# A change to a kernel

A Trainium2 kernel in raw Bass. Each change is traced through the code before it is run; then its result is given, and at the end why.

## The inputs

From the reference program:

~~~python
D_MODEL = 1024
BATCH = 1
SEQ = 512
DEPTH = 1
DEC_BATCH = 8
DEC_SEQ = 8
PAST_LEN = 2048
PAGE_SIZE = 128
ROPE_THETA = 500000.0
EPS = 1e-6
H_A = 8
HKV_A = 2
DH_A = 64
ROT_A = DH_A // 4
H_IDX = 4
D_IDX = 64
ROT_IDX = D_IDX // 4
TOPK_MAX = 256
H_B = 8
DN_B = 64
DR_B = 32
DV_B = 64
D_CQ = 384
D_C = 256
PEER_HEADS = 8
N_KEYS = 128
N_EXPERTS = N_KEYS * N_KEYS
D_KEY = 128
PEER_TOPK = 16
Q_BLOCK = 128
PEER_BLOCK = 128
IN_WIDTHS = (H_A * DH_A, HKV_A * DH_A, HKV_A * DH_A, H_IDX * D_IDX, D_IDX, H_IDX, D_CQ, D_C, DR_B)
IN_OFFSETS = tuple(sum(IN_WIDTHS[:i + 1]) for i in range(len(IN_WIDTHS) - 1))
D_IN = sum(IN_WIDTHS)
D_MIX = H_A * DH_A + H_B * DV_B
kernel_name = "hymba_dsa_mla_peer_step"
_drawn_inputs = setup_inputs
def setup_inputs(seed: int = 0) -> dict:
    key = jax.random.key(seed)
    ks = jax.random.split(key, 32)
    f32 = jnp.float32
    n_pages = PAST_LEN // PAGE_SIZE
    n_used = DEC_BATCH * n_pages
    n_phys = n_used + max(1, n_used // 4)
    def nrm(k, shape, scale=1.0):
        return jax.random.normal(k, shape, f32) * scale
    def gain(k, d):
        return 1.0 + 0.05 * jax.random.normal(k, (d,), f32)
    page_table = jax.random.permutation(ks[7], n_phys)[:n_used].reshape(DEC_BATCH, n_pages).astype(jnp.int32)
    return {
        'x_prompt': nrm(ks[0], (BATCH, SEQ, D_MODEL)),
        'x_sample': nrm(ks[1], (DEC_BATCH, DEC_SEQ, D_MODEL)),
        'cache_a_k': nrm(ks[2], (n_phys, PAGE_SIZE, HKV_A, DH_A)),
        'cache_a_v': nrm(ks[3], (n_phys, PAGE_SIZE, HKV_A, DH_A)),
        'cache_a_kidx': nrm(ks[4], (n_phys, PAGE_SIZE, D_IDX)),
        'cache_b_ckv': nrm(ks[5], (n_phys, PAGE_SIZE, D_C)),
        'cache_b_kpe': nrm(ks[6], (n_phys, PAGE_SIZE, DR_B)),
        'page_table': page_table,
        'g_norm_mix': gain(ks[8], D_MODEL),
        'w_in': nrm(ks[9], (D_MODEL, D_IN), D_MODEL ** -0.5),
        'g_q_a': gain(ks[10], DH_A),
        'g_k_a': gain(ks[11], DH_A),
        'g_k_idx': gain(ks[12], D_IDX),
        'g_cq': gain(ks[13], D_CQ),
        'w_uq': nrm(ks[14], (D_CQ, H_B * (DN_B + DR_B)), D_CQ ** -0.5),
        'g_ckv': gain(ks[15], D_C),
        'w_uk': nrm(ks[16], (D_C, H_B * DN_B), D_C ** -0.5),
        'w_uv': nrm(ks[17], (D_C, H_B * DV_B), D_C ** -0.5),
        'g_q_b': gain(ks[18], DN_B + DR_B),
        'g_k_b': gain(ks[19], DN_B + DR_B),
        'w_out': nrm(ks[20], (D_MIX, D_MODEL), D_MIX ** -0.5),
        'g_norm_ffn': gain(ks[21], D_MODEL),
        'w_peer_q': nrm(ks[22], (D_MODEL, PEER_HEADS * D_KEY), D_MODEL ** -0.5),
        'peer_sub_keys': nrm(ks[23], (PEER_HEADS, 2, N_KEYS, D_KEY // 2), (D_KEY // 2) ** -0.5),
        'peer_u': nrm(ks[24], (N_EXPERTS, D_MODEL), D_MODEL ** -0.5),
        'peer_v': nrm(ks[25], (N_EXPERTS, D_MODEL), PEER_HEADS ** -0.5),
    }
def setup_inputs(seed=0):
    import zlib
    import numpy as np
    out = dict(_drawn_inputs(seed))
    spreads = {}
    factors = {'g_q_a': 3.614, 'g_cq': 3.957, 'g_q_b': 4.176, 'g_k_b': 3.906}
    for name, (base, spread) in spreads.items():
        noise = np.random.default_rng([zlib.crc32(name.encode()), seed]).standard_normal(out[name].shape)
        drawn = base * np.exp(spread * noise) if base else spread * noise
        out[name] = __import__('jax').numpy.asarray(drawn.astype(out[name].dtype))
    for name, factor in factors.items():
        out[name] = (out[name] * factor).astype(out[name].dtype)
    return out
~~~

## The kernel

This version passes the check below. Parts that the changes do not touch are left out, as marked.

~~~python
from contextlib import ExitStack
import concourse.bass as bass
from concourse import mybir
F32 = mybir.dt.float32
I32 = mybir.dt.int32
U32 = mybir.dt.uint32
ALU = mybir.AluOpType
ACT = mybir.ActivationFunctionType
AX = mybir.AxisListType.X
ds = bass.ds
P = 128
D = 1024
SEQ = 512
NB, NT = 8, 8
NTOK = NB * NT
PAST = 2048
PAGE = 128
NPG = PAST // PAGE
NPHYS = 160
HA, KVA, DH = 8, 2, 64
HI, DI = 4, 64
HB, DN, DR, DV = 8, 64, 32, 64
DQK = DN + DR
DCQ, DC = 384, 256
PH, NK, DK, TK = 8, 128, 128, 16
# ... lines 26 to 29 left out
NTILE = SEQ // P + 1
# ... lines 31 to 35 left out
G = HA // KVA
KTOP_P = min(256, SEQ // 4)
KTOP_S = min(256, (PAST + NT) // 4)
# ... lines 39 to 41 left out
def program(nc, a, o):
    ctx = ExitStack()
    with ctx:
# ... lines 45 to 102 left out
        work.at = qk_at
# ... lines 104 to 111 left out
        after = Region(KEPT_END, SIZE)
        w_out = after.view(KD, D)
        g_ffn = after.view(D)
        skT = after.view(PH, NK)
        iota16 = after.view(TK)
# ... lines 117 to 121 left out
        w_all = after.view(NB, HI * NT)
        PERS_END = after.at
        HBUF_AT = SIZE - 2 * D
        hbuf = Region(HBUF_AT, SIZE).view(2, D)
        att = Region(PERS_END, HBUF_AT)
        s_cur = att.view(2, SEQ)
# ... lines 128 to 134 stand in the diff
        w_diag = att.view(HI, NTOK)
        early = Region(OT_AT, att.at)
        ukT = early.view(4, DC)
        sk = early.view(PH * 2, DK // 2)
# ... lines 139 to 142 left out
        I_ROW_AT = late.at
        sel_s = late.view(NPG + 1, NTOK)
        oT_s = late.view(KD, P)
        i_row = Region(I_ROW_AT, late.at).view(PAST + NT)
        olT = late.view(2, HB, NTOK)
        experts = late.view(NTILE, P, dt=U32)
        gates = late.view(NTILE, P)
        acts = late.view(2, P)
        wts = late.view(2, P)
        accT = late.view(KD, P)
# ... lines 153 to 158 left out
        c_s = pages_of_c.view(NPG + 1, DC + 1)
        w_out_0 = Region(OT_AT, HBUF_AT).view(KD, SEQ)
        X_END = 14480
# ... lines 162 to 167 left out
        pe_s = mixer.view(NPG + 1, DR)
# ... lines 169 to 171 left out
        X = Region(0, X_END)
# ... lines 173 to 175 left out
        sv = X.view(PH, 2, TK)
        si = X.view(PH, 2, TK, dt=U32)
        sif = X.view(PH, 2, TK)
        SPK_AT = X.at
        s_pk = X.view(2 * PH, NK)
        cand = Region(SPK_AT, X_END).view(PH, TK * TK)
        hot = Region(SPK_AT, X_END).view(PH * TK, TK)
        cv = X.view(PH, TK)
        ci = X.view(PH, TK, dt=U32)
        ci2 = X.view(PH, TK, dt=U32)
        cif = X.view(2, PH, TK)
        esel = X.view(2, PH, TK)
        m_gate = X.view(PH)
        X = Region(0, X_END)
# ... lines 190 to 193 left out
        X = Region(0, X_END)
# ... lines 195 to 230 left out
        S = {n: sem(n) for n in (
# ... lines 232 to 238 left out
            "kidx_in0", "kidx_in1", "kidxT_made", "i_turned", "i_ready", "i_scored", "i_evac", "i_summed", "i_rows", "i_kept", "i_chosen", "i_back", "sel_made", "sel_kept",
# ... lines 240 to 244 left out
        def hold(eng, s, value):
            if value > 0:
                eng.wait_ge(s, value)
        def meet(eng, k):
            eng.drain()
            eng.sem_inc(all_here, 1)
            eng.wait_ge(all_here, 5 * k)
        NCONST = 16 * (12 + HA + KVA)
# ... lines 253 to 260 stand in the diff
        def tile_of(k):
            t = min(k // P, NTILE - 1)
            return t, k - t * P
        def fetch_u(k):
            return k + max(0, k - LAG)
        def fetch_v(m):
            return min(m + LAG + 1, NCOLS) + m
# ... lines 268 to 285 stand in the diff
            for name, first, last, marks in chain:
                assert first >= end, (name, first, end)
                end = last
                for j in range(marks):
                    plan[first + j * (last - first) // marks].append(name)
        def advance(k, parts):
            for name in plan[k]:
                if name in parts:
                    next(parts[name])
        def all_of(steps):
            for _ in steps:
                pass
        def over(parts):
            for name, part in parts.items():
                assert next(part, None) is None and sum(x.count(name) for x in plan) > 0, name
        def unit(n):
            blk, kind, i = UNITS[n]
            nk = (blk + 1) * P
            rows = slice(blk * P, nk)
# ... lines 305 to 310 left out
        def _(sp):
            sp.dma_start(ident[:], a["c_ident"]).then_inc(ident_in, 16)
            sp.dma_start(xall[:, 0:4, :], a["x_prompt"].rearrange("a (t p) d -> p (a t) d", p=P)).then_inc(x_in, 16)
            for half in range(2):
                sp.dma_start(xall[NTOK * half:NTOK * (half + 1), 4, :], a["x_sample"].rearrange("a t d -> (a t) d")).then_inc(x_in, 16)
# ... lines 316 to 327 left out
            sp.dma_start(g_ckv[:], row("g_ckv", DC)).then_inc(const_in, 16)
# ... lines 329 to 332 left out
            def store(t, dst):
                n = P if dst == "p" else NTOK
                for name, c0, w in (("a_k", OKA, 128), ("a_v", OVA, 128), ("a_kidx", OKI, DI), ("b_ckv", OCKV, DC), ("b_kpe", OKPE, DR)):
                    out = o[f"{dst}_{name}"]
                    rows = out[ds(t * P, P), :] if dst == "p" else out
                    sp.dma_start(rows, cur[0:n, c0:c0 + w]).then_inc(rows_out, 16)
            sp.sem_inc(rows_left, 1)
            with sp.Fori(0, NTILE - 1) as t:
# ... lines 341 to 343 left out
                sp.sem_inc(rows_left, 1)
# ... lines 345 to 347 left out
            sp.sem_inc(rows_left, 1)
            meet(sp, 1)
            def load_w_out(dst, c0, w):
                for k in range(KVA):
                    rows = a["w_out"][k * G * DH:(k + 1) * G * DH, c0:c0 + w].rearrange("(g d) n -> d g n", g=G)
                    sp.dma_start(dst[k * DH:(k + 1) * DH, 0:G, :], rows).then_inc(S["w_out_in"], 16)
# ... lines 354 to 359 left out
            sp.dma_start(iota16[:], a["c_iota16"]).then_inc(S["g_ffn_in"], 16)
# ... lines 361 to 382 left out
            def mixer_b(b):
                for q in range(NPG + 4):
                    yield
                    if q == NPG + 2 and b + 1 < NB:
# ... lines 387 to 390 left out
                for j in range(15):
                    if j in (10, 11, 12) and b + 1 < NB:
                        hold(sp, S["b_weighted"], 3 * b + j - 9)
# ... lines 394 to 401 stand in the diff
                yield
                for b in range(NB):
                    for j in range(MI):
                        if j == 4 and b + 2 < NB:
                            hold(sp, S["i_turned"], 4 * (b + 1))
                            load_kidx(b + 2)
                        yield
            def index_rows():
                for j in range(6):
                    if j == 5:
                        hold(sp, S["i_rows"], 5)
                        load_w_pq()
                    yield
            def a_init():
                hold(sp, S["a_made"], 1)
                load_k(0)
                yield
                load_v(0)
                yield
# ... lines 421 to 430 left out
            def latent():
                hold(sp, S["bo_kept"], NB)
                load_w_out(w_out_0, 0, SEQ)
                load_w_out(w_out_1, SEQ, SEQ)
                yield
                hold(sp, S["ao_kept"], NB)
                load_w_pq()
                yield
# ... lines 439 to 445 left out
            sp.wait_ge(S["b_made"], 1)
# ... lines 447 to 449 left out
            parts = {f"b{b}": mixer_b(b) for b in range(NB)}
# ... lines 451 to 453 left out
            for k in range(STEPS):
                advance(k, parts)
            over(parts)
            all_of(y_store(NTILE - 1))
            sp.wait_ge(S["y_out"], 16 * NTILE)
        @block.gpsimd
        def _(pool):
            meet(pool, 1)
            def fetch(f, table, t, n):
                r = f % NRING
                hold(pool, freed[r], f // NRING)
                pool.indirect_dma_start(ring[:, r, :], None, a[table], bass.IndirectOffsetOnAxis(ap=experts[:, t, n:n + 1], axis=0)).then_inc(landed[r], 16)
            pool.wait_ge(S["o_up"], 2 * 4)
            for k in range(NCOLS + LAG):
# ... lines 468 to 474 stand in the diff
        @block.scalar
        def _(act):
            sc = nc.scalar.activation
# ... lines 478 to 503 left out
            def project(t, following):
# ... lines 505 to 526 left out
                nc.scalar.activation(vb[:, ds(t, 1), :], ps[7][:].unsqueeze(1), ACT.Copy).then_inc(up_ready, 1)
# ... lines 528 to 547 left out
            for i in range(1, 4):
                act.wait_ge(S["idx_summed"], i)
                nk = (i + 1) * P
                for h in range(HI):
                    act.wait_ge(S["idx_scored"], HI * (i - 1) + h + 1)
                    sc(relus[:, h, 0:nk], ps[4 + h][:, 0:nk], ACT.Relu).then_inc(S["idx_relu"], 1)
            def prepare():
# ... lines 555 to 563 left out
                sc(q_pe[0:DR], qbT[DN:DQK, :, SAMP:SAMP + NTOK], ACT.Copy).then_inc(S["compact"], 1)
# ... lines 565 to 587 left out
            def norm(t, junk):
                hold(act, S["mixed"], 2 * t + 2)
                sc(junk, xall[:, t, :], ACT.Square, accum_out=stat[:, 40:41]).then_inc(S["f_sum"], 1)
# ... lines 591 to 593 left out
                sc(stat[:, 42:43], stat[:, 41:42], ACT.Sqrt).then_inc(S["f_root"], 1)
# ... lines 595 to 598 left out
            for n in range(NU):
# ... lines 600 to 604 left out
                def keep_p(m):
# ... lines 606 to 608 left out
                    sc(pT[:, m % 2, 0:w], ps[2 + m % 2][:, 0:w], ACT.Copy).then_inc(S["pT_ready"], 1)
# ... lines 610 to 619 left out
            def route(t, packed=False, started=False):
                if not started:
                    yield from norm(t, h2T[:].rearrange("p c k -> p (c k)"))
                yield
                act.wait_ge(S["h_turned"], t + 1)
                for j, bank in enumerate((3, 5)):
                    last = sc(h2T[:, 4 * j:4 * j + 4, :], ps[bank][:].rearrange("p (c k) -> p c k", c=4), ACT.Copy)
                last.then_inc(S["h2T"], 1)
                yield
                def keep_q(j, bank):
                    act.wait_ge(S["q_up"], 2 * t + j + 1)
# ... lines 631 to 637 stand in the diff
                    sc(s_pk[rows, x:x + 4, :], ps[bank][rows, :].rearrange("p (h k) -> p h k", h=4), ACT.Copy).then_inc(S["s_kept"], 1)
                for j in range(4):
                    yield
# ... lines 641 to 647 left out
                keep_s(1, 5)
                yield
                keep_s(2, 3)
# ... lines 651 to 666 stand in the diff
                    if 2 <= q <= NPG + 2:
                        n = n0 + q - 2
                        act.wait_ge(S["nope"], n + 1)
                        hold(act, S["reduced"], n - 1)
                        sc(sq_s[:, n % 2, :], ps[2][:], ACT.Square).then_inc(S["squared"], 1)
                    yield
                    if q <= NPG:
# ... lines 674 to 676 left out
                        sc(cT_s[:, n % 2, 0:2, :], ps[n % 2][:, 0:2 * P].rearrange("p (c k) -> p c k", c=2), ACT.Copy)
                        sc(cT_s[0:DR, n % 2, 2, :], ps[n % 2][0:DR, 2 * P:3 * P], ACT.Copy).then_inc(S["c_ready"], 1)
# ... lines 679 to 681 left out
                sc(norm_s[:], norm_s[:], ACT.Sqrt).then_inc(S["b_root"], 1)
# ... lines 683 to 685 left out
                sc(s_s[:], s_s[:], ACT.Exp, scale=DQK ** -0.5).then_inc(S["b_exped"], 1)
# ... lines 687 to 692 left out
            def index():
                yield
                yield
                act.wait_ge(S["kidxT_made"], 1)
                for b in range(NB):
                    for j in range(4):
                        yield
                        act.wait_ge(S["i_turned"], 4 * b + j + 1)
                        hold(act, S["i_scored"], b)
                        if j == 0:
                            sc(kidxT[0:DI, NPG, 0:NT], kiT_s[0:DI, b * NT:(b + 1) * NT], ACT.Copy)
                        sc(kidxT[0:DI, 4 * j:4 * j + 4, :], ps[3 + 2 * (j % 2)][0:DI, :].rearrange("p (g k) -> p g k", g=4), ACT.Copy).then_inc(S["i_ready"], 1)
                    for j in range(4):
                        yield
            def index_rows():
                for q in range(5):
                    yield
                    act.wait_ge(S["i_rows"], q + 1)
                    w = 4 * P if q < 4 else NT
                    sc(i_row[0:NTOK, 4 * P * q:4 * P * q + w], ps[3 + 2 * (q % 2)][0:NTOK, 0:w], ACT.Copy).then_inc(S["i_kept"], 1)
                yield
            def chosen_keys():
                yield
                yield
                act.wait_ge(S["i_back"], 2)
                sc(sel_s[:, 0:8, :], ps[3][:].rearrange("p (g t) -> p g t", g=8), ACT.Copy)
                sc(sel_s[:, 8:16, :], ps[5][:].rearrange("p (g t) -> p g t", g=8), ACT.Copy).then_inc(S["sel_kept"], 1)
                yield
                act.wait_ge(S["i_back"], 3)
                act.wait_ge(S["sel_made"], 1)
                sc(sel_s[0:NT, NPG, :], ps[3][0:NT, 0:NTOK], ACT.Copy).then_inc(S["sel_kept"], 1)
                yield
            def mixer_a(b):
# ... lines 726 to 732 left out
                for q, (g0, n) in enumerate(group_cols(NPG + 1, 4)):
# ... lines 734 to 737 left out
                    sc(kT_s[:, q % 2, 0:n, :], ps[3][:, 0:n * P].rearrange("p (g k) -> p g k", g=n), ACT.Copy).then_inc(S["k_ready"], 1)
# ... lines 739 to 742 left out
                sc(sa_s[:], sa_s[:], ACT.Exp, scale=DH ** -0.5).then_inc(S["a_exped"], 1)
# ... lines 744 to 746 left out
                for c in range(KVA):
                    r = slice(64 * c, 64 * c + 64)
                    last = sc(oT_s[r, 0:G, b * NT:(b + 1) * NT], ps[5][r, 32 * c:32 * c + 32].rearrange("p (g t) -> p g t", g=G), ACT.Copy)
                last.then_inc(S["ao_kept"], 1)
                yield
            def latent():
                yield
                act.wait_ge(S["v_lat"], 1)
                for j in range(4):
                    for c in range(2):
                        r = slice(64 * c, 64 * c + 64)
                        sc(oT_s[r, G + j, 0:NTOK], ps[3][r, P * j + 64 * c:P * j + 64 * c + 64], ACT.Copy)
                act.drain()
                sc(oT_s[:, :, NTOK:2 * NTOK], oT_s[:, :, 0:NTOK], ACT.Copy).then_inc(S["lat_kept"], 1)
                yield
# ... lines 762 to 769 stand in the diff
                hold(act, S["y_turned"], t)
                for j in range(2):
                    last = sc(accT[:, 4 * j:4 * j + 4, :], ps[6 + j][:].rearrange("p (c k) -> p c k", c=4), ACT.Copy)
                last.then_inc(S["accT"], 1)
            for k in range(STEPS):
                m = k - LAG
                if k % GRP == 1 and 1 < k <= NCOLS + 1:
                    j = k // GRP - 1
                    act.wait_ge(S["dotted"], j + 1)
                    t, n = tile_of(GRP * j)
                    sc(acts[:, t % 2, n:n + GRP], acts[:, t % 2, n:n + GRP], ACT.Gelu_apprx_tanh).then_inc(S["gelu"], 1)
                if 0 <= m < NCOLS:
                    t, n = tile_of(m)
                    if m % GRP == 0:
                        act.wait_ge(S["wts"], m // GRP + 1)
# ... lines 785 to 787 left out
                    sc(ring[:, r, :], ring[:, r, :], ACT.Copy, scale=wts[:, t % 2, n:n + 1]).then_inc(S["scaled_row"], 1)
# ... lines 789 to 793 left out
        def _(dve):
            v = nc.vector
            def settle():
                dve.drain()
# ... lines 798 to 812 left out
            def x_norm(t):
                hold(dve, x_sum, t + 1)
                v.tensor_scalar(stat[:, 1:2], stat[:, 0:1], 1.0 / D, EPS, ALU.mult, ALU.add).then_inc(x_mean, 1)
# ... lines 816 to 820 left out
            def project(t, following):
                hold(dve, tile_kept, t + 1)
                hold(dve, cur_ready, t + 1)
                at = 0
# ... lines 825 to 836 left out
                v.tensor_scalar(stat[:, 28:29], stat[:, 28:29], 1.0 / DC, EPS, ALU.mult, ALU.add).then_inc(cur_mean, 1)
# ... lines 838 to 840 left out
                heads = cur[:, 0:640].rearrange("p (h d) -> p h d", d=DH)
# ... lines 842 to 853 left out
                v.tensor_copy(kb[:, :, DN:DQK], cur[:, OKPE:OKPE + DR].unsqueeze(1).broadcast_to([P, HB, DR])).then_inc(cur_normed, 1)
# ... lines 855 to 866 left out
                v.tensor_scalar(stat[:, 32:48], stat[:, 32:48], 1.0 / DQK, EPS, ALU.mult, ALU.add).then_inc(up_mean, 1)
# ... lines 868 to 873 left out
                v.tensor_tensor(qb[:], qb[:], g_qk[:, 0:1, :].broadcast_to([P, HB, DQK]), ALU.mult).then_inc(up_normed, 1)
# ... lines 875 to 887 left out
            dve.sem_inc(S["idx_summed"], 1)
            rows = [sel[:, i - 1, 0:(i + 1) * P] for i in range(1, 4)]
            seen = [causal[:, 384 - i * P:384 - i * P + (i + 1) * P] for i in range(4)]
            for i in range(1, 4):
# ... lines 892 to 895 left out
                dve.sem_inc(S["idx_summed"], 1)
            def mix_add(t, banks):
                for j, bank in enumerate(banks):
                    dve.wait_ge(S["o_up"], 2 * t + j + 1)
                    x1 = xall[:, t, 512 * j:512 * j + 512]
                    v.tensor_tensor(x1, x1, ps[bank][:], ALU.add).then_inc(S["mixed"], 1)
            def norm(t):
                yield
                dve.wait_ge(S["f_sum"], t + 1)
                v.tensor_scalar(stat[:, 41:42], stat[:, 40:41], 1.0 / D, EPS, ALU.mult, ALU.add).then_inc(S["f_mean"], 1)
# ... lines 906 to 924 left out
            for n in range(NU):
# ... lines 926 to 940 left out
                if blk < 3:
                    v.match_replace(row_, stat[:, 8:16], row_, TAKEN)
                    if n % 16 == 15:
                        settle()
                        v.tensor_scalar(row_, row_, TAKEN, -NEG, ALU.is_equal, ALU.mult)
                        settle()
                        v.scalar_tensor_tensor(row_, row_, NEG, seen[blk + 1], ALU.add, ALU.add)
                if n == 26:
                    mix_add(0, (6, 7))
# ... lines 950 to 955 left out
            settle()
            out(NU - 1)
            def route(t):
# ... lines 959 to 965 stand in the diff
                    for x in range(n):
                        v.max(values(x)[:, 0:8], scores(x))
                        if x == half - 1:
# ... lines 969 to 971 left out
                    for x in range(n):
                        v.max_index(indices(x)[:, 0:8], values(x)[:, 0:8], scores(x))
                        if x == half - 1:
# ... lines 975 to 977 left out
                    for x in range(n):
                        v.match_replace(scores(x), values(x)[:, 0:8], scores(x), TAKEN)
                        if x == half - 1:
# ... lines 981 to 983 left out
                    for x in range(n):
                        v.max(values(x)[:, 8:16], scores(x))
                        if x == half - 1:
# ... lines 987 to 989 left out
                    for x in range(n):
                        v.max_index(indices(x)[:, 8:16], values(x)[:, 8:16], scores(x))
                        if x == half - 1:
# ... lines 993 to 1061 stand in the diff
                    if q == 0:
                        dve.wait_ge(S["pe_in"], 16 * (NPG + 1) * (b + 1))
                        v.tensor_tensor(pe_sq[:], pe_s[:], pe_s[:], ALU.mult).then_inc(S["pe_sq"], 1)
                        settle()
                        v.tensor_reduce(pe_norm[:], pe_sq[:], AX, ALU.add)
                        settle()
                    if q >= 3:
                        n = n0 + q - 3
                        dve.wait_ge(S["squared"], n + 1)
                        v.tensor_reduce(norm_s[:, q - 3, :], sq_s[:, n % 2, :].rearrange("p (h d) -> p h d", h=HB), AX, ALU.add).then_inc(S["reduced"], 1)
# ... lines 1072 to 1080 left out
                v.tensor_scalar(norm_s[:], norm_s[:], 1.0 / DQK, EPS, ALU.mult, ALU.add).then_inc(S["b_mean"], 1)
# ... lines 1082 to 1093 left out
                v.tensor_reduce(m_s[:], s_s[:].rearrange("p g c -> p c g"), AX, ALU.max).then_inc(S["bm_part"], 1)
# ... lines 1095 to 1103 left out
                v.tensor_tensor(s_s[:], s_s[:], ps[4][:, P:P + NTOK].unsqueeze(1).broadcast_to([P, NPG + 1, NTOK]), ALU.subtract).then_inc(S["b_centered"], 1)
# ... lines 1105 to 1109 left out
                v.tensor_scalar(o_s[0:NTOK, 0:DC], ps[4][0:NTOK, 0:DC], stat[0:NTOK, 21:22], None, ALU.mult).then_inc(S["bo_scaled"], 1)
# ... lines 1111 to 1113 left out
            def index():
                v.memset(kidxT[:, NPG, :], 0.0)
                settle()
                dve.sem_inc(S["kidxT_made"], 1)
                yield
                yield
                for b in range(NB):
                    for _ in range(6):
                        yield
                    dve.wait_ge(S["i_scored"], b + 1)
                    w = w_all[:, b:b + 1, :]
                    v.scalar_tensor_tensor(w_relu[:, 0:NPG, :], ps[3][:].rearrange("p (g x) -> p g x", g=NPG), 0.0, w.broadcast_to([P, NPG, HI * NT]), ALU.max, ALU.mult)
                    v.scalar_tensor_tensor(w_relu[:, NPG:, :], ps[5][:, 0:HI * NT].unsqueeze(1), 0.0, w, ALU.max, ALU.mult).then_inc(S["i_evac"], 1)
                    settle()
                    yield
                    v.tensor_reduce(i_all[:, :, b * NT:(b + 1) * NT], w_relu[:].rearrange("p g (h t) -> p g t h", h=HI), AX, ALU.add).then_inc(S["i_summed"], 1)
                    settle()
# ... lines 1131 to 1143 stand in the diff
                    v.match_replace(scores, stat[0:NTOK, 24:32], scores, TAKEN)
                    settle()
                    yield
            def chosen_keys():
                v.tensor_scalar(scores, scores, TAKEN, -NEG, ALU.is_equal, ALU.mult)
                settle()
                v.tensor_scalar(scores, scores, NEG, None, ALU.add)
                settle()
                v.tensor_tensor(news, news, new_rows[:], ALU.add).then_inc(S["i_chosen"], 1)
                yield
                yield
                dve.wait_ge(S["i_back"], 2)
                v.memset(sel_s[:, NPG, :], NEG).then_inc(S["sel_made"], 1)
                yield
                yield
            def a_init():
                dve.wait_ge(S["sel_kept"], 2)
                v.memset(k_s[:, NPG, :], 0.0)
                v.memset(v_s[:, NPG, :], 0.0)
                v.memset(q_blk[:], 0.0)
                settle()
                v.memset(v_s[:, :, P:P + 1], 1.0)
                settle()
                dve.sem_inc(S["a_made"], 1)
                yield
                yield
            def mixer_a(b):
                for j in range(12):
                    for i, (g0, g1) in enumerate(((0, 8), (8, 16), (16, 17))):
                        if j == (5, 9, 11)[i]:
# ... lines 1174 to 1176 left out
                            v.tensor_tensor(sa_s[:, g0:g1, :].rearrange("p g (h t) -> p g h t", h=HA),
                                            ps[5][:, 0:n * NTOK].rearrange("p (g h t) -> p g h t", g=n, h=HA), m, ALU.add).then_inc(S["a_evac"], 1)
                    yield
                settle()
                v.tensor_reduce(a_m[:], sa_s[:].rearrange("p g c -> p c g"), AX, ALU.max).then_inc(S["am_part"], 1)
# ... lines 1182 to 1190 left out
                v.tensor_tensor(sa_s[:], sa_s[:], ps[5][:, 0:NTOK].unsqueeze(1).broadcast_to([P, NPG + 1, NTOK]), ALU.subtract).then_inc(S["a_centered"], 1)
# ... lines 1192 to 1201 left out
            def mix_sample():
                yield
                yield
                yield
                mix_add(4, (3, 5))
                yield
            def y_add(t):
                yield
                dve.wait_ge(S["y_turned"], t + 1)
                for j, bank in enumerate((3, 5)):
                    n = P if t < NTILE - 1 else NTOK
                    x1 = xall[0:n, t, 512 * j:512 * j + 512]
                    last = v.tensor_tensor(x1, x1, ps[bank][0:n, :], ALU.add)
                last.then_inc(S["y_added"], 1)
                yield
                yield
# ... lines 1218 to 1226 stand in the diff
                    f = fetch_u(k)
                    r = f % NRING
                    dve.wait_ge(landed[r], 16 * (f // NRING + 1))
                    v.scalar_tensor_tensor(ring[:, r, :], ring[:, r, :], 1.0, hbuf[:, t % 2, :], ALU.mult, ALU.mult,
                                           accum_out=acts[:, t % 2, n:n + 1]).then_inc(freed[r], 1)
                    if k % GRP == GRP - 1:
                        settle()
                        dve.sem_inc(S["dotted"], 1)
                if k % GRP == 2 and 2 < k <= NCOLS + 2:
                    j = k // GRP - 1
                    t, n = tile_of(GRP * j)
                    dve.wait_ge(S["gelu"], j + 1)
                    v.tensor_tensor(wts[:, t % 2, n:n + GRP], acts[:, t % 2, n:n + GRP], gates[:, t, n:n + GRP], ALU.mult).then_inc(S["wts"], 1)
                advance(k, parts)
            over(parts)
            dve.wait_ge(S["accT"], NTILE)
            v.tensor_tensor(accT[:, :, 0:NTOK], accT[:, :, 0:NTOK], accT[:, :, NTOK:2 * NTOK], ALU.add).then_inc(S["accT_s"], 1)
            all_of(y_add(NTILE - 1))
        @block.tensor
        def _(pe):
# ... lines 1247 to 1391 left out
            def route(t, packed=False, started=False):
# ... lines 1393 to 1409 left out
                def score_keys(j, bank):
                    for x in range(4):
                        h, half = 4 * (j // 2) + x, j % 2
# ... lines 1413 to 1421 left out
                pe.wait_ge(S["s_kept"], 4 * t + 1)
                score_keys(2, 3)
                yield
                pe.wait_ge(S["s_kept"], 4 * t + 2)
# ... lines 1426 to 1432 left out
            def mixer_b(b):
                n0 = (NPG + 1) * b
                cols = slice(b * NT, (b + 1) * NT)
                for q in range(NPG + 4):
                    n = n0 + q
                    if q <= NPG:
# ... lines 1439 to 1448 left out
                        te.transpose(ps[n % 2][0:DR, 2 * P:3 * P], pe_s[:, q, :], ident[:]).then_inc(S["c_turned"], 1)
# ... lines 1450 to 1491 left out
            def index():
                yield
                yield
                for b in range(NB):
                    pe.wait_ge(S[f"kidx_in{b % 2}"], 16 * NPG * (b // 2 + 1))
                    hold(pe, S["i_evac"], b)
                    for q in range(4):
                        hold(pe, S["i_ready"], 4 * b + q - 1)
                        for g in range(4):
                            last = te.transpose(ps[3 + 2 * (q % 2)][0:DI, g * P:(g + 1) * P], kidx[b % 2][:, 4 * q + g, :], ident[:])
                        last.then_inc(S["i_turned"], 1)
                        yield
                    yield
                    pe.wait_ge(S["i_ready"], 4 * (b + 1))
                    q = qi_s[0:DI, :, b * NT:(b + 1) * NT]
                    for g in range(NPG + 1):
                        dst = (ps[3][:, g * 32:g * 32 + 32] if g < NPG else ps[5][:, 0:32]).rearrange("p (h t) -> p h t", h=HI)
                        last = te.matmul(dst, kidxT[0:DI, g, :], q, start=True, stop=True)
                    last.then_inc(S["i_scored"], 1)
                    yield
                    yield
                    yield
            def index_rows():
                pe.wait_ge(S["i_summed"], NB)
                for q, (g0, n) in enumerate(group_cols(NPG + 1, 4)):
                    hold(pe, S["i_kept"], q - 1)
                    for g in range(n):
                        last = te.transpose(ps[3 + 2 * (q % 2)][0:NTOK, g * P:(g + 1) * P], i_all[:, g0 + g, :], ident[:])
                    last.then_inc(S["i_rows"], 1)
                    yield
                yield
            def chosen_keys():
                yield
                pe.wait_ge(S["i_chosen"], 1)
                pe.wait_ge(S["s_kept"], 4 * 3)
                for q in range(2):
                    for g in range(8):
                        last = te.transpose(ps[3 + 2 * q][:, g * NTOK:(g + 1) * NTOK], i_row[0:NTOK, (8 * q + g) * P:(8 * q + g + 1) * P], ident[0:NTOK, 0:NTOK])
                    last.then_inc(S["i_back"], 1)
                yield
                pe.wait_ge(S["sel_kept"], 1)
                te.transpose(ps[3][0:NT, 0:NTOK], news_of(), ident[0:NTOK, 0:NTOK]).then_inc(S["i_back"], 1)
                yield
                yield
# ... lines 1536 to 1585 left out
            def latent():
                pe.wait_ge(S["bo_kept"], NB)
                pe.wait_ge(S["ao_kept"], NB)
                for j in range(4):
                    for c in range(2):
                        last = te.matmul(ps[3][:, j * P:(j + 1) * P], w_uv[:, c, j * P:(j + 1) * P], olT[:, c, 2 * j:2 * j + 2, :].rearrange("p h t -> p (h t)"), start=(c == 0), stop=(c == 1))
                last.then_inc(S["v_lat"], 1)
                yield
                yield
            def mix_sample():
                pe.wait_ge(S["lat_kept"], 1)
                for j, (bank, w) in enumerate(((3, w_out_0), (5, w_out_1))):
                    pe.wait_ge(S["w_out_in"], 48 * 3)
                    for c in range(KD):
                        last = te.matmul(ps[bank][:], oT_s[:, c, :], w[:, c, :], start=(c == 0), stop=(c == KD - 1))
                        if c == 3:
                            yield
                    last.then_inc(S["o_up"], 1)
                    yield
            def y_turn(t):
                n = P if t < NTILE - 1 else NTOK
                if t < NTILE - 1:
                    pe.wait_ge(S["accT"], t + 1)
                else:
                    pe.wait_ge(S["accT_s"], 1)
                hold(pe, S["y_added"], t)
                if t == 1:
                    pe.wait_ge(S["sel_kept"], 2)
                if t == 2:
                    pe.wait_ge(S["ao_kept"], NB - 2)
                for c in range(KD):
                    last = te.transpose(ps[3 + 2 * (c // 4)][0:n, (c % 4) * P:(c % 4 + 1) * P], accT[:, c, 0:n], ident[:])
                last.then_inc(S["y_turned"], 1)
                yield
                yield
                yield
            parts = {f"b{b}": mixer_b(b) for b in range(NB)}
            parts.update({f"a{b}": mixer_a(b) for b in range(NB)})
            parts.update({f"r{t}": route(t, packed=t == 4) for t in range(1, NTILE)})
            parts.update({f"y{t}": y_turn(t) for t in range(4)})
            parts.update(idx=index(), rows=index_rows(), sel=chosen_keys(), lat=latent(), mixS=mix_sample())
            for k in range(STEPS):
                m = k - LAG - 1
# ... lines 1629 to 1653 left out
def shape_constants():
# ... lines 1655 to 1659 left out
    def rope(n_rot):
        half = n_rot // 2
# ... lines 1662 to 1688 left out
~~~

## The check

Each version is built for the chip and then run in the instruction-level simulator with its race detector on. The run must end, and the outputs must be finite and agree with the reference within bounds. A version can fail by a data race, a semaphore race, a deadlock, NaN or inf, wrong values, a read of memory that it has not written, or a refusal by the build. The simulator fills memory that was never written with NaN and refuses most reads of bytes that still belong to an earlier tile. The race detector takes semaphore waits and drains, with what follows from them, as order. Queue order serves between TensorE's matmuls and transposes, except in the row-tile case below; on another engine it does not order a compute instruction's write after an earlier compute instruction's read, whatever the distance. It also counts as data races, when nothing orders them, two engines on one PSUM bank and 32-partition quadrant, reads included; two matmuls from different row tiles of one tiling mode into one bank and quadrant; and two Pool instructions in which different Q7 cores both read or both write the same 16 partitions, the cores being counted from each operand's start partition. A wait on an engine's compute instruction covers its earlier compute instructions. Most reads of SBUF or PSUM bytes last written under another tensor's name are refused, padding included.

## Change 1, to the kernel above

~~~diff
--- before.py
+++ after.py
@@ -128,7 +128,7 @@
         p_cur = att.view(2, SEQ)
         pT = att.view(2, SEQ)
         o_blk = att.view(2, KD, P)
-        assert KTOP_P == P
+        assert KTOP_P == P and KTOP_S == 8 * 32
         sel = att.view(3, SEQ)
         OT_AT = att.at
         oT = att.view(4, KD, P)
@@ -253,8 +253,8 @@
         UNITS = [(blk, kind, i) for blk in range(4) for kind in "ba" for i in range(8)]
         NU = len(UNITS)
         LAST_B = max(n for n, u in enumerate(UNITS) if u[1] == "b")
-        LAG = 40
-        GRP = 32
+        LAG = 22
+        GRP = 16
         COLS = [P, P, P, P, P // 2]
         NCOLS = sum(COLS)
         STEPS = NCOLS + LAG + 4
@@ -268,18 +268,18 @@
         MB = 2 * (NPG + 4) + 15
         MA, MI, MR, MC = 22, 8, 19, 34
         C_PAGES = [(0, 6), (6, 12), (12, NPG + 1)]
-        chain_b = [(f"b{b}", 3 + 58 * b, 3 + 58 * (b + 1), MB) for b in range(NB)]
-        chain_a = [("r1", 0, 20, MR), ("c1", 20, 56, MC), ("idx", 57, 130, 2 + NB * MI), ("rows", 130, 136, 6), ("r2", 144, 160, MR), ("c2", 160, 192, MC),
-                   ("top0", 192, 226, 32), ("y0", 226, 229, 3), ("top1", 229, 262, 32), ("sel", 262, 266, 4), ("r3", 266, 280, MR), ("c3", 280, 306, MC),
-                   ("a_init", 306, 310, 2), ("y1", 310, 313, 3)]
-        at = 313
+        chain_b = [(f"b{b}", 24 + 55 * b, 24 + 55 * (b + 1), MB) for b in range(NB)]
+        chain_a = [("c0b", 0, 56, MC), ("r1", 56, 66, MR), ("c1", 66, 116, MC), ("idx", 116, 164, 2 + NB * MI), ("rows", 164, 170, 6),
+                   ("y0", 170, 173, 3), ("top0", 173, 188, 10), ("r2", 188, 196, MR), ("c2", 196, 246, MC), ("top1", 246, 260, 10),
+                   ("r3", 260, 268, MR), ("c3", 268, 312, MC), ("top2", 312, 370, 44), ("y1", 370, 372, 3), ("sel", 372, 376, 4), ("a_init", 376, 379, 2)]
+        at = 379
         for b in range(NB):
             if b == NB - 2:
-                chain_a.append(("y2", 428, 431, 3))
-                at = 431
-            chain_a.append((f"a{b}", at, at + 19, MA))
-            at += 19
-        chain_a += [("lat", 469, 472, 2), ("mixS", 476, 480, 4), ("r4", 484, 496, MR), ("c4", 496, 511, MC), ("y3", 128 * 4 + LAG + 3, 128 * 4 + LAG + 6, 3)]
+                chain_a.append(("y2", at, at + 2, 3))
+                at += 2
+            chain_a.append((f"a{b}", at, at + 12, MA))
+            at += 12
+        chain_a += [("lat", 478, 480, 2), ("mixS", 480, 484, 4), ("r4", 486, 496, MR), ("c4", 496, 511, MC), ("y3", 128 * 4 + LAG + 3, 128 * 4 + LAG + 6, 3)]
         plan = [[] for _ in range(STEPS)]
         for chain in (chain_b, chain_a):
             end = 0
@@ -394,8 +394,8 @@
                         load_c(b + 1, j - 10)
                     yield
             def index():
-                hold(sp, S["chosen"], 2)
-                hold(sp, S["f_exped"], 2)
+                hold(sp, S["chosen"], 3)
+                hold(sp, S["f_exped"], 3)
                 load_kidx(0)
                 yield
                 load_kidx(1)
@@ -468,7 +468,9 @@
                 if k < NCOLS:
                     t, n = tile_of(k)
                     if n == 0:
-                        pool.wait_ge(S["chosen"], t + 1)
+                        pool.wait_ge(S["chosen"], t + 1 + (t > 0))
+                    if k == P // 2:
+                        pool.wait_ge(S["chosen"], 2)
                     fetch(fetch_u(k), "peer_u", t, n)
                 if k >= LAG:
                     fetch(fetch_v(k - LAG), "peer_v", *tile_of(k - LAG))
@@ -631,7 +633,8 @@
                     sc(qpT[:, 4 * j:4 * j + 4, :], ps[bank][:].rearrange("p (h k) -> p h k", h=4), ACT.Copy).then_inc(S["q_kept"], 1)
                 def keep_s(j, bank):
                     act.wait_ge(S["routed"], 4 * t + j + 1)
-                    hold(act, S["chosen"], t)
+                    if t:
+                        hold(act, S["chosen"], t + 1)
                     rows, x = slice(0, P), 4 * j
                     if packed:
                         rows, x = slice(NTOK * (j // 2), NTOK * (j // 2) + NTOK), 4 * (j % 2)
@@ -651,16 +654,16 @@
                 yield
                 keep_s(3, 5)
                 yield
-            def gate(t, heads=PH):
+            def gate(count, h0=0, h1=PH):
                 for _ in range(MC - 3):
                     yield
-                act.wait_ge(S["f_centered"], t + 1)
-                sc(cv[:, 0:heads], cv[:, 0:heads], ACT.Exp).then_inc(S["f_exped"], 1)
+                act.wait_ge(S["f_centered"], count)
+                sc(cv[:, h0:h1], cv[:, h0:h1], ACT.Exp).then_inc(S["f_exped"], 1)
                 yield
                 yield
                 yield
             all_of(route(0, started=True))
-            all_of(gate(0))
+            all_of(gate(1, 0, PH // 2))
             def mixer_b(b):
                 n0 = (NPG + 1) * b
                 for q in range(NPG + 4):
@@ -762,8 +765,8 @@
             parts = {f"b{b}": mixer_b(b) for b in range(NB)}
             parts.update({f"a{b}": mixer_a(b) for b in range(NB)})
             parts.update({f"r{t}": route(t, packed=t == 4) for t in range(1, NTILE)})
-            parts.update({f"c{t}": gate(t, PH if t < 4 else PH // 2) for t in range(1, NTILE)})
-            parts.update(idx=index(), rows=index_rows(), sel=chosen_keys(), lat=latent())
+            parts.update({f"c{t}": gate(t + 2, 0, PH if t < 4 else PH // 2) for t in range(1, NTILE)})
+            parts.update(c0b=gate(2, PH // 2, PH), idx=index(), rows=index_rows(), sel=chosen_keys(), lat=latent())
             def take_sums(t):
                 f = fetch_v(sum(COLS[:t + 1]) - 1)
                 act.wait_ge(freed[f % NRING], f // NRING + 1)
@@ -959,7 +962,9 @@
                 yield from norm(t)
                 for _ in range(MR - 4):
                     yield
-            def choose_experts(t, heads=PH):
+            def choose_experts(t, h0=0, h1=PH):
+                heads = h1 - h0
+                count = t + (1 if t or h0 else 0) + 1
                 dve.wait_ge(S["s_kept"], 4 * t + 4)
                 def top16(values, indices, scores, n):
                     half = n // 2
@@ -993,69 +998,64 @@
                             yield
                     settle()
                     yield
-                where = [(4 * (x // 8) + x % 4, x // 4 % 2) for x in range(2 * heads)]
-                yield from top16(lambda x: sv[:, where[x][0], where[x][1], :], lambda x: si[:, where[x][0], where[x][1], :], lambda x: s_pk[:, x, :], 2 * heads)
-                v.tensor_tensor(cand[:, 0:heads].rearrange("p h (i j) -> p h i j", i=TK), sv[:, 0:heads, 0, :].unsqueeze(3).broadcast_to([P, heads, TK, TK]),
-                                sv[:, 0:heads, 1, :].unsqueeze(2).broadcast_to([P, heads, TK, TK]), ALU.add)
-                yield
-                v.tensor_copy(sif[:, 0:heads], si[:, 0:heads])
-                settle()
-                yield
-                yield from top16(lambda x: cv[:, x, :], lambda x: ci[:, x, :], lambda x: cand[:, x, :], heads)
-                v.tensor_scalar(ci2[:, 0:heads], ci[:, 0:heads], TK - 1, None, ALU.bitwise_and)
-                v.tensor_scalar(ci[:, 0:heads], ci[:, 0:heads], 4, None, ALU.logical_shift_right)
-                settle()
-                yield
-                v.tensor_copy(cif[:, 0, 0:heads], ci[:, 0:heads])
-                v.tensor_copy(cif[:, 1, 0:heads], ci2[:, 0:heads])
+                where = [(4 * (x // 8) + x % 4, x // 4 % 2) for x in range(2 * PH)]
+                yield from top16(lambda x: sv[:, where[x + 2 * h0][0], where[x + 2 * h0][1], :], lambda x: si[:, where[x + 2 * h0][0], where[x + 2 * h0][1], :], lambda x: s_pk[:, x + 2 * h0, :], 2 * heads)
+                v.tensor_tensor(cand[:, h0:h1].rearrange("p h (i j) -> p h i j", i=TK), sv[:, h0:h1, 0, :].unsqueeze(3).broadcast_to([P, heads, TK, TK]),
+                                sv[:, h0:h1, 1, :].unsqueeze(2).broadcast_to([P, heads, TK, TK]), ALU.add)
+                yield
+                v.tensor_copy(sif[:, h0:h1], si[:, h0:h1])
+                settle()
+                yield
+                yield from top16(lambda x: cv[:, h0 + x, :], lambda x: ci[:, h0 + x, :], lambda x: cand[:, h0 + x, :], heads)
+                v.tensor_scalar(ci2[:, h0:h1], ci[:, h0:h1], TK - 1, None, ALU.bitwise_and)
+                v.tensor_scalar(ci[:, h0:h1], ci[:, h0:h1], 4, None, ALU.logical_shift_right)
+                settle()
+                yield
+                v.tensor_copy(cif[:, 0, h0:h1], ci[:, h0:h1])
+                v.tensor_copy(cif[:, 1, h0:h1], ci2[:, h0:h1])
                 settle()
                 yield
                 for half in range(2):
-                    place = cif[:, half, 0:heads].rearrange("p h k -> p (h k)").unsqueeze(2).broadcast_to([P, heads * TK, TK])
-                    v.tensor_tensor(hot[:, 0:heads * TK], place, iota16[:].unsqueeze(1).broadcast_to([P, heads * TK, TK]), ALU.is_equal)
+                    place = cif[:, half, h0:h1].rearrange("p h k -> p (h k)").unsqueeze(2).broadcast_to([P, heads * TK, TK])
+                    v.tensor_tensor(hot[:, h0 * TK:h1 * TK], place, iota16[:].unsqueeze(1).broadcast_to([P, heads * TK, TK]), ALU.is_equal)
                     settle()
                     yield
-                    hot4 = hot[:, 0:heads * TK].rearrange("p (h k) j -> p h k j", h=heads)
-                    v.tensor_tensor(hot4, hot4, sif[:, 0:heads, half, :].unsqueeze(2).broadcast_to([P, heads, TK, TK]), ALU.mult)
+                    hot4 = hot[:, h0 * TK:h1 * TK].rearrange("p (h k) j -> p h k j", h=heads)
+                    v.tensor_tensor(hot4, hot4, sif[:, h0:h1, half, :].unsqueeze(2).broadcast_to([P, heads, TK, TK]), ALU.mult)
                     settle()
                     yield
-                    v.tensor_reduce(esel[:, half, 0:heads], hot4, AX, ALU.add)
+                    v.tensor_reduce(esel[:, half, h0:h1], hot4, AX, ALU.add)
                     settle()
                     yield
-                v.tensor_copy(m_gate[:, 0:heads], cv[:, 0:heads, 0:1].rearrange("p h a -> p (h a)"))
-                settle()
-                v.tensor_tensor(cv[:, 0:heads], cv[:, 0:heads], m_gate[:, 0:heads].unsqueeze(2).broadcast_to([P, heads, TK]), ALU.subtract).then_inc(S["f_centered"], 1)
-                yield
-                v.scalar_tensor_tensor(experts[:, t, 0:heads * TK].unsqueeze(1), esel[:, 0:1, 0:heads].rearrange("p a h k -> p a (h k)"), float(NK),
-                                       esel[:, 1:2, 0:heads].rearrange("p a h k -> p a (h k)"), ALU.mult, ALU.add)
+                v.tensor_copy(m_gate[:, h0:h1], cv[:, h0:h1, 0:1].rearrange("p h a -> p (h a)"))
+                settle()
+                v.tensor_tensor(cv[:, h0:h1], cv[:, h0:h1], m_gate[:, h0:h1].unsqueeze(2).broadcast_to([P, heads, TK]), ALU.subtract).then_inc(S["f_centered"], 1)
+                yield
+                v.scalar_tensor_tensor(experts[:, t, h0 * TK:h1 * TK].unsqueeze(1), esel[:, 0:1, h0:h1].rearrange("p a h k -> p a (h k)"), float(NK),
+                                       esel[:, 1:2, h0:h1].rearrange("p a h k -> p a (h k)"), ALU.mult, ALU.add)
                 settle()
                 dve.sem_inc(S["chosen"], 1)
                 yield
                 yield
-                dve.wait_ge(S["f_exped"], t + 1)
-                v.tensor_reduce(m_gate[:, 0:heads], cv[:, 0:heads], AX, ALU.add)
-                settle()
-                v.reciprocal(m_gate[:, 0:heads], m_gate[:, 0:heads])
-                settle()
-                v.tensor_tensor(gates[:, t, 0:heads * TK].rearrange("p (h k) -> p h k", h=heads), cv[:, 0:heads], m_gate[:, 0:heads].unsqueeze(2).broadcast_to([P, heads, TK]), ALU.mult)
-                settle()
-                yield
-            choosing = choose_experts(0)
+                dve.wait_ge(S["f_exped"], count)
+                v.tensor_reduce(m_gate[:, h0:h1], cv[:, h0:h1], AX, ALU.add)
+                settle()
+                v.reciprocal(m_gate[:, h0:h1], m_gate[:, h0:h1])
+                settle()
+                v.tensor_tensor(gates[:, t, h0 * TK:h1 * TK].rearrange("p (h k) -> p h k", h=heads), cv[:, h0:h1], m_gate[:, h0:h1].unsqueeze(2).broadcast_to([P, heads, TK]), ALU.mult)
+                settle()
+                yield
+            choosing = choose_experts(0, 0, PH // 2)
             for i in range(MC):
                 next(choosing)
-                if i == 4:
-                    mix_add(1, (6, 7))
-                if i == 8:
-                    mix_add(2, (0, 1))
-                if i == 12:
-                    mix_add(3, (2, 4))
-                if i == 14:
-                    v.memset(c_s[:, NPG, :], 0.0)
-                    v.memset(pe_s[:, NPG, :], 0.0)
-                    settle()
-                    v.memset(c_s[:, :, DC:DC + 1], 1.0)
-                    settle()
-                    dve.sem_inc(S["b_made"], 1)
+            for t, banks in ((1, (6, 7)), (2, (0, 1)), (3, (2, 4))):
+                mix_add(t, banks)
+            v.memset(c_s[:, NPG, :], 0.0)
+            v.memset(pe_s[:, NPG, :], 0.0)
+            settle()
+            v.memset(c_s[:, :, DC:DC + 1], 1.0)
+            settle()
+            dve.sem_inc(S["b_made"], 1)
             def mixer_b(b):
                 n0 = (NPG + 1) * b
                 for q in range(NPG + 4):
@@ -1131,13 +1131,12 @@
                     yield
             scores = i_row[0:NTOK, :]
             news = i_row[0:NTOK, PAST:PAST + NT]
-            def top_keys(first):
-                if first:
+            def top_keys(r0, r1):
+                if r0 == 0:
                     dve.wait_ge(S["i_kept"], 5)
                     v.tensor_tensor(news, news, new_rows[:], ALU.add)
                     settle()
-                assert KTOP_S // 8 == 32
-                for _ in range(16):
+                for _ in range(r0, r1):
                     v.max(stat[0:NTOK, 24:32], scores)
                     settle()
                     yield
@@ -1218,9 +1217,9 @@
             parts = {f"b{b}": mixer_b(b) for b in range(NB)}
             parts.update({f"a{b}": mixer_a(b) for b in range(NB)})
             parts.update({f"r{t}": route(t) for t in range(1, NTILE)})
-            parts.update({f"c{t}": choose_experts(t, PH if t < 4 else PH // 2) for t in range(1, NTILE)})
+            parts.update({f"c{t}": choose_experts(t, 0, PH if t < 4 else PH // 2) for t in range(1, NTILE)})
             parts.update({f"y{t}": y_add(t) for t in range(4)})
-            parts.update(idx=index(), top0=top_keys(True), top1=top_keys(False), sel=chosen_keys(), a_init=a_init(), mixS=mix_sample())
+            parts.update(c0b=choose_experts(0, PH // 2, PH), idx=index(), top0=top_keys(0, 5), top1=top_keys(5, 10), top2=top_keys(10, 32), sel=chosen_keys(), a_init=a_init(), mixS=mix_sample())
             for k in range(STEPS):
                 if k < NCOLS:
                     t, n = tile_of(k)
~~~

### Trace

1. The hunks in order.
 - Assert: adds `KTOP_S == 8 * 32`.
 - `LAG` 40→22, `GRP` 32→16: timing of fetches, `dotted`, `gelu`, `wts`.
 - Chains: new slots; `c0b`, `top2` added; b chains at 24+55b.
 - sp `index()`: `chosen` and `f_exped` thresholds 2→3.
 - Pool: `chosen` waits become t+1+(t>0), plus 2 at k=64.
 - ACT: `keep_s` hold, `gate` by count and head range, `c0b` gate.
 - DVE: `choose_experts` by head range, mix_adds moved after the loop, `top_keys(r0, r1)`, parts.

2. Constants. NCOLS = 4*128+64 = 576, STEPS = 576+22+4 = 602. MB = 2*20+15 = 55. `b0` spans 24..79, `b7` ends 24+440 = 464. `lat` starts at 478, after b7. Chain a: ... `a_init` 376..379, `at`=379; a0..a5 end at 379+72 = 451; `y2` 451..453; a6 453..465, a7 465..477; `lat` 478, `mixS` 480..484, `r4` 486, `c4` 496..511, `y3` 512+25 = 537..540 < 602. Ordering assertion holds: 0,56,66,116,164,170,173,188,196,246,260,268,312,370,372,376,379. All ascend.

3. Yield counts against marks. `over` does `next(part, None) is None`, which runs the tail. DVE `choose_experts`: MC=34 unchanged; heads enter `top16` by n, whose yields come at half and end, so the count does not depend on heads. `top_keys`: each round has two yields: printed `v.max`, settle, yield, `match_replace`, settle, yield. 5 rounds = 10 marks, 10 marks, 22 rounds = 44 marks. Total 32 rounds = 256 keys. `index` marks 2+64 = 66 as before. Closed.

4. Expert deadlines. u fetch of column k at t=0 needs `chosen`≥1 for n 0..63 (heads 0-3, 64 columns) and ≥2 at k=64. `c0b` covers steps 0..56; its `chosen` increment is mark 31 of 34, at about step 49–51, and the DVE consumes column k at step k, waiting `landed`. Column 64 is met after step 56. Pool runs ahead, yet waits. Order on DVE is c0b before column 64: no cycle. Tile 1: `chosen`≥3; `c1` at 66..116, before step 128. Tile 2 needs 4: c2 196..246 <256. Tile 3 needs 5: c3 268..312 <384. Tile 4 needs 6: c4 496..511 <512. Chosen values after each: 1,2,3,4,5,6. Matches.

5. The v side: `fetch_v` of m uses experts of the same tile, already awaited at the u fetch earlier in Pool order. Ring: `f = k+max(0,k-LAG)`; `fetch_v(m)=min(m+LAG+1,NCOLS)+m`. At k=22: fetch_u=22, v fetch m=0: min(23)+0=23. k=23: 24; consistent, order preserved. `hold(freed, f//NRING)` needs the release of fetch f-NRING. NRING is not printed. With LAG smaller, Pool's interleave needs less, and consumers run in the same interleaved order; u(k) at step k, v(m) at step m+LAG (ACT) and +1 (PE). v fetch f needs f-NRING released; only preceding fetches. Closes on any NRING that is sufficiently small or large, since all releases precede in consumer order.

6. Gates deadline with GRP=16. DVE computes `dotted` at k%16==15. For group j, ACT gelu at k%16==1, `j=k//16-1`: k=17 → j=0, in range 1<k≤577; k=577 → j=35, last of 36 groups. DVE at k=18 multiplies `gates[:,0,0:16]`; gates for heads 0..3 written in the pre-loop? `choosing` runs `MC` nexts; the gates write precedes the 34th yield, so it is complete. ACT scale for m at step m+22: m=0 at k=22, needs `wts`≥1, from DVE k=18. m=16 at k=38: wts from DVE 34. Column 64..79 gates: DVE k=82, c0b is finished at 56. Tile 1 gates: k≥146; c1 finished. Tile 4: columns 512.. at k=530; c4 finished 511. Does `tile_of(GRP*j)` stay in one tile? 16 divides 128. `if k % GRP == 1` versus `2`: fine.

7. WAR on acts/wts double buffers. `acts[:, t%2]` for tile 2 at column 256 overwrites tile 0: gelu and wts for tile 0 ended at k=130; ordered by DVE's own wts wait on gelu. `wts[t%2]` tile 2 group written at DVE k=274; ACT reads of tile 0 end at m=127, k=149. DVE's order after ACT reads: is it waited? Gelu of group 16 at ACT k=273 follows ACT scale at k=149, and DVE waits `gelu` 17. A wait on an engine's compute instruction covers its earlier compute instructions. Closed. The `dotted` wait by ACT, then DVE writing acts of a following group: different columns.

8. `f_exped`/`f_centered` counts. ACT waits `f_centered` 1 for gate(1), 2 for c0b, t+2 for tiles 1-4: 3,4,5,6. DVE `count = t + (1 if t or h0 else 0) + 1`: t=0,h0=0→1; h0=4→2; t=1→3; t=4→6. Equal. c0b `s_kept` wait ≥4: already true.

9. `keep_s` overwrite of `s_pk`. Tile 1: hold `chosen`≥2, i.e. both halves. Tile 4: ≥5, after c3. But `cand` and `hot` alias `s_pk` from SPK_AT. Is `s_pk` for heads 4..7 intact when c0b begins? `s_pk` has 16 rows of 128 = 2048 words. `cand` is (8,256)=2048 words; `cand[:,0:4]` covers words 0..1023. `where[x+2*h0]`: with h0=4, rows 8..15, words 1024..2047. First-half `hot[:,0:64]` is 64*16 = 1024 words, again 0..1023. So the first half leaves rows 8..15 intact. Second half: cand[4:8] words 1024..2047 over its own rows. The where map: x=0..7 → heads 0..3; x=8..15 → heads 4..7. Good.

10. c0b reads s_pk rows 8..15 last written by ACT; disjoint bytes from the first half's cand. `cand` top16 runs match_replace in place. Write-after-read in DVE: `cand[h0:h1]` written after `match_replace` and `max_index` reads of s_pk; the top16 ends with settle. The `cand` add has no settle shown but `yield`, `sif` copy, then `settle` before the cand read. `hot` write follows settles. Same as the old sequence.

11. `X` region under c0b: `sv`, `si`, `cv` are in use within steps 0..56. What else occupies X from steps 0 on? `X = Region(0, X_END)` is reopened twice with views left out (190–193, 195–230). Formerly the gap between c0 and r1 was nil, and r1, c1 (steps 0..56) used the same X region while b0 ran from step 3. So c0b coexists with b0 as c1 did. r1 at 56..66 writes h2T and qpT; are these aliases of `sv`..`m_gate`? c0b has ended on DVE, its gates write settled at step 54; the old schedule had r1's writers after c0 likewise. `norm` waits and `keep_q` lines are partly left out. Question: does ACT at r1 write bytes DVE reads in c0b's last marks (`cv`, `m_gate`)? Views in one X continuing after `s_pk` and `cv` are distinct from `hbuf`; qpT/h2T lie at 173–175 or the later regions.

12. r1's earlier stages, `h2T`/`qpT`. ACT at step 56 runs norm(1) with junk into h2T, not waiting on DVE's c0b except through `dve` f_mean, which comes in DVE order after c0b. The Square into h2T itself precedes that. Under the old plan ACT's r1 at step 0 could precede the DVE end of c0's last mark; ACT had waited only f_centered 1, while DVE still computed experts and gates from cv, esel, m_gate. So h2T cannot overlap those in the passing code. `cand`/`hot` reads in c0b precede f_centered 2, which ACT awaits. Likewise the hold before s_pk.

13. `hbuf[:, t%2]` : tile 2's norm writes hbuf[0] in r2 at 188..196, after column 127 and before 256. Tile 3 in r3 (260..268) writes hbuf[1] while tile 1's columns end at 255. Tile 1 r1 at 56: hbuf[1] free. r4 486..496 writes hbuf[0], tile 2's columns end at 383. Good. Old r2 began at 144, r3 at 266.

14. PSUM banks 3 and 5 are shared by idx, route, y, a. Cross-part waits: `chosen_keys` on PE holds `s_kept` 12 — tiles 0..2 only; was sel previously before r3; now sel is after r3 (268). PE transposes into ps[3], ps[5] at `sel` while ACT's r3 keep_s reads could be pending: s_kept must reach 16 to cover tile 3. Does `i_chosen` cover it? PE waits `i_chosen`≥1, from DVE in sel, after c3 in DVE order, where `dve.wait_ge(S["s_kept"], 4*3+4)`. So ordered transitively.

15. `y0` at 170 now follows `rows` and precedes r2; `y1` at 370 precedes sel. PE `y_turn(0)` writes banks 3/5 after `index_rows`: ACT's `i_kept` reads of the last two groups must be done. y_turn(0) waits `accT`≥1 and `y_added` 0. The accT copy comes from ACT `take_sums(0)`. When does ACT issue it? Tile 0's last v column is m=127, ACT step 149, PE step 150; take_sums is near step 151, before `rows` at 164 in ACT order. So `accT`≥1 does not cover the `i_kept` reads. Formerly y0 at 226 followed c2, r2 with routes. y_turn special-cases t==1 with `sel_kept` 2 (old: y1 after sel via a_init) and t==2 with ao_kept. Now y0 directly follows rows: q=4 (bank 3, rows 0..63, NT columns) and q=3 (bank 5) are copied by ACT. PE in index_rows holds `i_kept` q-1, so at q=4 it holds 3: groups 0..2 kept. Groups 3 and 4 are not awaited.

16. Can PE learn otherwise? PE in `route` r2 comes later. Between rows (ends 170) and y0's transposes on PE, mixer_b runs: PE waits on ACT's `c_ready` in b2 (134..189). PE's c_ready waits cover earlier ACT instructions: at step 165–170 PE in b parts waits for ACT events issued around the same steps, and the ring matmul wait `scaled_row` at m=k-23: PE step 170 waits the ACT scale for m=147, issued at ACT step 169 . The ACT index_rows part q yields: q=0 copy happens after the first yield, so marks are 164: nothing, 165: q=0, ..., 169: q=4. ACT order within a step: scale first, then `advance` presumably. PE at step 170 waits scaled_row of step 169, which precedes the q=4 copy in step 169. It covers q=3 (step 168), not q=4. PE order of matmul and advance within step 170 is left out.

17. b2 at step 170: local step 36 of 55, each one mark. q loop takes two marks per q, so 36 is q=18: PE waits there on ACT's `squared`/c_ready are left out. DVE `i_kept` 5 is awaited only in top0 at 173. Also y_turn writes c=0..3 in bank 3 over [0:128] partitions.

18. In the old plan r2 followed rows, with waits likely on DVE/ACT turns; y1 followed a_init then; y1's added `sel_kept` wait marks exactly this kind of hand-off. For y1 now: after top2, preceded by r3's banks; `s_kept` not awaited by PE but y_turn(1) waits sel_kept 2! sel now lies after y1 (370 before 372). PE at y1 waits `sel_kept`≥2, which ACT raises in `chosen_keys` after `i_back`≥2, which PE raises only in `sel`, later in PE order. y_turn is not in the diff: the line `if t == 1: pe.wait_ge(S["sel_kept"], 2)` stands.

19. Check the order on PE: plan[370..371] holds y1, plan[372..375] holds sel. PE's first `next` of y1 at step 370 executes that wait in its instruction stream. i_back increments are emitted at step 373 and later on PE. The only increments of `sel_kept` are the two ACT copies, each behind i_back 2 and 3. The cycle is closed: PE waits for itself. The bank 3 race of step 15 is possible on timing; the hang is certain, though the race at step 170 would come earlier if real, and step 16 leaves it open on lines left out.

20. Forecast: the experts halves, LAG and GRP close by count. The fault met on every schedule is PE's `sel_kept` wait in y1 ahead of its own `i_back`, so the run should stop in deadlock, with the y0 bank hand-off as the lesser, earlier possibility.

Verdict before the run: it deadlocks (chance of passing: 4 in 100).

### Result

The version failed with a data race.

~~~text
PsumBankConflict: PSUM bank conflict (core 0): PE WRITE(ps3) and the earlier Activation READ(ps3) both use PSUM bank 3, partitions 0-31, and nothing orders them: the earlier instruction is Activation instruction #727 and engine PE is only synchronized with Activation instructions through #726.
Prior Instruction I-15362 : ACT Activation wait:S[i_rows]>=5 out=[dt.float32@region_set+33252:[[44360, 64], [1, 8]]] in=[dt.float32@ps3_set:[[512, 64], [1, 8]], 0, 1, 0] func=ActivationFunctionType.Copy  update:S[i_kept]++1
Current Instruction I-24944 :  PE Matmult wait:S[accT]>=1 out=[dt.float32@ps3_set:[[512, 128], [1, 128]]] in=[dt.float32@ident_set:[[128, 128], [1, 128]], dt.float32@region_set+36132:[[44360, 128], [1, 128]]] start_tensor_calc=True stop_tensor_calc=True is_transpose=True tile_size=(128, 128) tile_position=(0, 0) 
~~~

## Trying a fix

Step 15 found it: ACT #727, I-15362, is the `q == 4` copy out of `ps[3]` that raises `i_kept` to 5; `y0`'s Matmult I-24944 waits only `accT` 1. Step 18's self-wait on `sel_kept` is mended too; `s_kept` 16 guards `y1`'s banks.

~~~diff
--- before.py
+++ after.py
@@ -1609,6 +1609,8 @@
                     pe.wait_ge(S["accT_s"], 1)
                 hold(pe, S["y_added"], t)
+                if t == 0:
+                    pe.wait_ge(S["i_kept"], 5)
                 if t == 1:
-                    pe.wait_ge(S["sel_kept"], 2)
+                    pe.wait_ge(S["s_kept"], 4 * 4)
                 if t == 2:
                     pe.wait_ge(S["ao_kept"], NB - 2)
~~~

`i_kept` 5 covers both last ACT reads before `y0`, and ACT reaches it at step 169 without needing `y0`. `s_kept` 16 comes from `r3`, ended at 268, so `y1` no longer waits for the later `sel`. `i_chosen` orders `sel` after `y1`'s adds. The remaining risk is `a0`, which now follows `sel` and `a_init`: it is likely ordered by key loads issued after `a_made`. Other moved neighbours rest on left-out lines. Chance of passing: 71 in 100.

The patched version passed the check.

The pass confirms that `i_kept` 5 orders `y0` after the copy; the patched version was not run on a chip. It cures both faults and keeps the change's plan. The `s_kept` wait may add nothing to `accT` 2 and was not tested alone; that it replaces `sel_kept` is what removes the self-wait. The forecast guessed at left-out lines for `a0`. Moving `y1` behind `a_init`, as before the change, is another place to mend that hang.

## Why change 1 failed

The rule that decides is the check's: accesses of two engines to one PSUM bank and quadrant must be ordered by waits, directly or through another engine. Here PE's write needs such an order after ACT's last read. Before the change, r2 stood between `rows` and `y0`, and PE's `s_kept` waits there covered ACT's earlier instructions, the q=4 copy included. By the old plan `accT` 1 covered it too: `rows` ended at 136, and with `LAG` 40 ACT scaled tile 0's last v column at step 167. In the new plan that scale is at step 149 and the copy at step 169; the call of `take_sums` itself is on lines left out.

The Trainium skill's PSUM page agrees: a TensorE write against a ScalarE read in one bank and quadrant, at the same time, raises `PSUM_COLLISION`, and the reader may get wrong data. Results on a chip can be wrong when the two accesses overlap in time.

The second fault has its own rule: an engine may not wait for a count that only its own later instructions lead to. Before the change `sel` came ahead of `y1`, so the `sel_kept` wait could be met. No run showed that hang, because the race came first.

The trace in hindsight. Step 20 is the wrong one: it calls the race "the lesser, earlier possibility" and prefers the hang as met "on every schedule". Steps 15 and 16 had already found the exact pair: `scaled_row` at PE step 170 covers ACT's q=3 copy but "not q=4". What remained was the search for a wait that closes it. The printed code offers none: `y_turn(0)` holds on `accT` and an empty `y_added`. Step 17's `c_ready` does not help either, since mark 36 of b2 is q=18, beyond `if q <= NPG`, and ACT raised the last `c_ready` of b2 at q=16, before the copy.

The detector judges missing order, not timing, and step 170 comes 200 steps before `y1` at 370, so an unordered pair there is met first. Steps 18 and 19 are sound about the hang, but it sits later. Step 19 is wrong to call the bank 3 race "possible on timing": without a wait that covers the q=4 copy, the pair is reported whatever the timing.

Step 5 closes with "any NRING that is sufficiently small or large", which says nothing. The reason to give is that the `wts` group of v column m holds u columns up to at most m+15, that DVE makes the group at step m+18 or earlier and so after u columns up to at most m+18, and that Pool fetches u columns up to m+22 before that v column.

To carry over. When a schedule change puts two users of a PSUM bank back to back, list for the second user's first access the wait, direct or through another engine, that covers the first user's last access, since the old gap may have carried that wait. An unordered pair early in the run outranks a certain hang later.
